# A change to a kernel

A Trainium2 kernel in raw Bass. Each change is traced through the code before it is run; then its result is given, and at the end why.

## The inputs

From the reference program:

~~~python
D_MODEL = 1024
BATCH = 1
SEQ = 128
DEPTH = 1
DEC_BATCH = 1
DEC_SEQ = 1024
PAST_LEN = 128
GRID_W = 64
HEAD_DIM = 64
ATTN_WIDTH = D_MODEL // 2
N_HEADS = ATTN_WIDTH // HEAD_DIM
N_KV_HEADS = max(N_HEADS // 4, 1)
Q_PER_KV = N_HEADS // N_KV_HEADS
KV_WIDTH = N_KV_HEADS * HEAD_DIM
CONV_WIDTH = D_MODEL - ATTN_WIDTH
CONV_K = 3
WINDOW = 128
BLOCK = 128
ROPE_BASE = 10000.0
AXIS_DIM = HEAD_DIM // 2
N_FREQ = AXIS_DIM // 2
N_GROUPS = 4
EXPERTS_PER_GROUP = 8
N_EXPERTS = N_GROUPS * EXPERTS_PER_GROUP
TOP_K = 2
D_EXPERT = D_MODEL // 4
IN_WIDTH = ATTN_WIDTH + 2 * KV_WIDTH + 3 * CONV_WIDTH
EPS = 1e-6
NEG = -1e30
SCALE = HEAD_DIM ** -0.5
kernel_name = "hybrid_swa_shortconv_hmoe_diffusion_step"
_drawn_inputs = setup_inputs
def setup_inputs(seed: int = 0) -> dict:
    key = jax.random.key(seed)
    ks = jax.random.split(key, 32)
    f32 = jnp.float32
    def nrm(k, shape, scale):
        return jax.random.normal(k, shape, f32) * scale
    L, D = DEPTH, D_MODEL
    return {
        "x_prompt": nrm(ks[0], (BATCH, SEQ, D), 1.0),
        "x_sample": nrm(ks[1], (DEC_BATCH, DEC_SEQ, D), 1.0),
        "cache_k": nrm(ks[2], (DEC_BATCH, DEPTH, PAST_LEN, N_KV_HEADS, HEAD_DIM), 1.0),
        "cache_v": nrm(ks[3], (DEC_BATCH, DEPTH, PAST_LEN, N_KV_HEADS, HEAD_DIM), 1.0),
        "c": nrm(ks[4], (DEC_BATCH, D), 1.0),
        "c_ctx": nrm(ks[5], (D,), 1.0),
        "w_mod": nrm(ks[6], (L, D, 6 * D), 0.5 * D ** -0.5),
        "b_mod": nrm(ks[7], (L, 6 * D), 0.02),
        "norm1_g": 1.0 + nrm(ks[8], (L, D), 0.02),
        "w_in": nrm(ks[9], (L, D, IN_WIDTH), D ** -0.5),
        "conv_w": nrm(ks[10], (L, CONV_K, CONV_WIDTH), CONV_K ** -0.5),
        "conv_b": nrm(ks[11], (L, CONV_WIDTH), 0.02),
        "sink": nrm(ks[12], (L, N_HEADS), 0.5),
        "attn_out_g": 1.0 + nrm(ks[13], (L, ATTN_WIDTH), 0.02),
        "conv_out_g": 1.0 + nrm(ks[14], (L, CONV_WIDTH), 0.02),
        "w_o": nrm(ks[15], (L, ATTN_WIDTH + CONV_WIDTH, D), (ATTN_WIDTH + CONV_WIDTH) ** -0.5),
        "norm2_g": 1.0 + nrm(ks[16], (L, D), 0.02),
        "w_coarse": nrm(ks[17], (L, D, N_GROUPS), D ** -0.5),
        "b_coarse": nrm(ks[18], (L, N_GROUPS), 0.01),
        "w_fine": nrm(ks[19], (L, D, N_EXPERTS), D ** -0.5),
        "b_fine": nrm(ks[20], (L, N_EXPERTS), 0.01),
        "w_gate": nrm(ks[21], (L, N_EXPERTS, D, D_EXPERT), D ** -0.5),
        "w_up": nrm(ks[22], (L, N_EXPERTS, D, D_EXPERT), D ** -0.5),
        "w_down": nrm(ks[23], (L, N_EXPERTS, D_EXPERT, D), D_EXPERT ** -0.5),
        "final_g": 1.0 + nrm(ks[24], (D,), 0.02),
    }
def setup_inputs(seed=0):
    import zlib
    import numpy as np
    out = dict(_drawn_inputs(seed))
    spreads = {}
    factors = {'norm1_g': 3.063,
     'conv_b': 8.0,
     'sink': 64.0,
     'attn_out_g': 8.0,
     'conv_out_g': 5.815,
     'norm2_g': 3.738,
     'b_coarse': 6.193,
     'b_fine': 8.0,
     'final_g': 8.106,
     'cache_k': 8.0,
     'cache_v': 8.0}
    for name, (base, spread) in spreads.items():
        noise = np.random.default_rng([zlib.crc32(name.encode()), seed]).standard_normal(out[name].shape)
        drawn = base * np.exp(spread * noise) if base else spread * noise
        out[name] = __import__('jax').numpy.asarray(drawn.astype(out[name].dtype))
    for name, factor in factors.items():
        out[name] = (out[name] * factor).astype(out[name].dtype)
    return out
~~~

## The kernel

This version passes the check below. Parts that the changes do not touch are left out, as marked.

~~~python
import concourse.bass as bass
from concourse import mybir
from contextlib import ExitStack
import numpy as np
P = 128
D = 1024
KD = D // P
N_LAT, N_CTX = 1024, 128
T = N_LAT + N_CTX
NT = T // P
NB = N_LAT // P
HD = 64
# ... lines 13 to 16 left out
GROUPS, PER_GROUP = 4, 8
NE = GROUPS * PER_GROUP
TOPK = 2
FE = 256
NROUTE = GROUPS + NE
IN_CHUNKS = 3 * CG + QG + 2
MODS = 12
# ... lines 24 to 26 left out
NEG = -1e30
# ... lines 28 to 30 left out
def build(nc, a):
    F32, F32R = mybir.dt.float32, mybir.dt.float32r
    I32, U32 = mybir.dt.int32, mybir.dt.uint32
# ... lines 34 to 37 left out
    def allocator(stack, side="left"):
        def sb(name, shape, dt=F32):
            return stack.enter_context(nc.sbuf_tensor(name, shape, dt, side=side))
        return sb
    def sem(name):
        return root.enter_context(nc.semaphore(name))
    early = []
    def sem_early(name):
        early.append(nc.alloc_semaphore(name))
        return early[-1]
    class Chain:
        def __init__(self, eng, name):
            self.eng, self.sem, self.count = eng, sem(name), 0
        def link(self, ins):
            ins.then_inc(self.sem, 1)
            self.count = self.count + 1
            self.eng.wait_ge(self.sem, self.count)
    def spread(ap, n):
        return ap.unsqueeze(2).to_broadcast([ap.shape[0], ap.shape[1], n])
    def at(ap, start, n):
        return ap[:, start:start + n] if isinstance(start, int) else ap[:, ds(start, n)]
    def raw(ap):
# ... lines 60 to 65 stand in the diff
        ident = sb("ident", [P, P])
# ... lines 67 to 74 stand in the diff
        slot_id = sb("slot_id", [P, P])
        er = sb("er", [P, 2, NE])
        ones = sb("ones", [P, P])
        eps_col = sb("eps_col", [P, 1])
        chain = Chain(None, "s_chain")
        s_const = sem("s_const")
        s_ident = sem("s_ident")
        s_fill = sem("s_fill")
        stack24 = ExitStack()
        sb24 = allocator(stack24)
        cat = sb24("cat", [P, KD, T])
        HALF, FC = KD // 2 * 2 * FE, FE // P
        LATER = [("slotf", [P, TOPK, NT], F32), ("entry", [P, TOPK, NT, 2, NE], F32),
                 ("tab", [P, NE], I32), ("tabg", [P, NE], I32), ("gtab", [P, NE], F32),
                 ("of_ctx", [P, NE], F32), ("tabacc", [P, 2 * NE], F32), ("count", [P, 1], I32),
                 ("gu_lo", [P, 3, 2, HALF], F32R), ("w_d", [P, 3, FC * D], F32)]
        def later_buffers(stack, suffix=""):
            return [allocator(stack)(name + suffix, shape, dt) for name, shape, dt in LATER]
        with ExitStack() as same:
            slotf, entry, tab, tabg, gtab, of_ctx, tabacc, count, gu_lo, w_d = later_buffers(same)
        with ExitStack() as same:
            for name, shape, dt in LATER[:8]:
                allocator(same)(name + "_y", shape, dt)
            yt = allocator(same)("yt", [P, NT, TOPK, D])
        with ExitStack() as same:
# ... lines 100 to 107 stand in the diff
            wmh = allocator(same)("wmh", [P, 2, 4 * T])
        h_hi = sb12("h_hi", [P, KD, T], F32R)
# ... lines 110 to 119 stand in the diff
        s_gemv = sem_early("s_gemv")
        s_modp = sem_early("s_modp")
        s_mcol = sem_early("s_mcol")
        s_s1 = sem_early("s_s1")
        s_std = sem_early("s_std")
        s_sq = sem_early("s_sq")
        s_rs = sem_early("s_rs")
        s_xn = sem_early("s_xn")
        s_xT = sem_early("s_xT")
        s_kept = sem_early("s_kept")
        s_keptd = sem_early("s_keptd")
        s_hm = sem_early("s_hm")
        s_hhi = sem_early("s_hhi")
        s_hlo = sem_early("s_hlo")
# ... lines 134 to 141 left out
        s_modp2 = sem("s_modp2")
# ... lines 143 to 161 left out
        with ExitStack() as st:
# ... lines 163 to 172 left out
            selcol = sb2("selcol", [P, 2])
# ... lines 174 to 189 left out
            NEXTRA = MODS - 4
# ... lines 191 to 194 left out
            with nc.Block() as block:
                @block.sync
                def _(sp):
# ... lines 198 to 221 left out
                    rows_in(2)
# ... lines 223 to 233 stand in the diff
                    first_slice(3)
# ... lines 235 to 237 left out
                    for n in range(2, IN_CHUNKS):
# ... lines 239 to 241 left out
                        if n == 12:
                            sp.wait_ge(s_gemv2, NEXTRA)
# ... lines 244 to 247 left out
                    sp.dma_start(a["new_k"], nat[:, 0:P]).then_inc(s_kvout, 16)
# ... lines 249 to 254 stand in the diff
                    act.wait_ge(s_fill, 2)
# ... lines 256 to 266 left out
                    def high(n):
# ... lines 268 to 270 left out
                        act.activation(w_hi[n % 2][:], w_raw[n % 2][:], ACT.Copy).then_inc(s_whi, 1)
# ... lines 272 to 314 left out
                    for n in range(NCONV, IN_CHUNKS + 1):
                        if n + 1 < IN_CHUNKS:
                            high(n + 1)
                        if n > NCONV:
# ... lines 319 to 326 left out
                            act.activation(groups(work[0][:]), banks((n - 1) % 2),
                                           ACT.Copy).then_inc(s_raw, 1)
                @block.vector
                def _(dve):
                    dve.memset(c_pad[:], 0.0).then_inc(s_fill, 1)
# ... lines 332 to 339 stand in the diff
                        dve.reciprocal(ssq[b][:, 0:1], ssq[b][:, 1:2]).then_inc(s_rs, 1)
# ... lines 341 to 343 left out
                        dve.tensor_scalar(xn[b][:], xs[:, t, :], ssq[b][:, 0:1], None,
                                          ALU.mult).then_inc(s_xn, 1)
                    def low(n):
                        dve.wait_ge(s_whi, n + 1)
                        dve.tensor_tensor(w_lo[n % 2][:], w_raw[n % 2][:], raw(w_hi[n % 2][:]),
                                          ALU.subtract).then_inc(s_wlo, 1)
# ... lines 350 to 366 left out
                    def h_low(k):
# ... lines 368 to 374 left out
                        dve.tensor_tensor(h_lo[:, k, :], h_now[:], raw(h_hi[:, k, :]),
                                          ALU.subtract).then_inc(s_hlo, 1)
                    norm(0)
# ... lines 378 to 389 stand in the diff
                    dve.wait_ge(s_kept, 5)
# ... lines 391 to 401 left out
                    for k in range(4, KD):
# ... lines 403 to 410 stand in the diff
                        if n % 3:
                            low(n)
                        if n - 2 < NEXTRA:
                            keep_slice(n - 2)
                        if n % 3 == 2:
                            dve.wait_ge(s_xin, g + 1)
                            dve.wait_ge(s_proj, n)
                            dve.tensor_tensor(groups(u_sb[:]), banks((n - 1) % 2),
                                              groups(xin_sb[:]), ALU.mult).then_inc(s_taken, 1)
# ... lines 420 to 461 left out
                    for part, blocks in enumerate([range(0, 4), range(4, 8), range(8, 9)]):
                        dve.wait_ge(s_turned, part + 2)
                        first, nb = blocks[0], len(blocks)
                        src = PS[:, 6 + (part + 1) % 2, 0:nb * P].rearrange("p (b n) -> p b n", n=P)
                        dve.tensor_copy(v_nat[:, first:first + nb, :], src).then_inc(s_nat, 1)
                @block.tensor
                def _(pe):
# ... lines 469 to 510 left out
                    def slice_sum(m):
                        pe.wait_ge(s_wmb, 16 * (m + 1))
                        if m:
                            pe.wait_ge(s_modp2, m)
# ... lines 515 to 523 left out
                    mod_sum(0, 4)
# ... lines 525 to 531 stand in the diff
                    mod_cols(1, 6)
# ... lines 533 to 618 left out
        with ExitStack() as st:
# ... lines 620 to 640 left out
            with nc.Block() as block:
                @block.sync
                def _(sp):
                    sp.dma_start(neg_sink[:], a["sink"].to_broadcast([P, H])).then_inc(s_sink, 16)
                    sp.dma_start(band[:], a["band"]).then_inc(s_sink, 16)
                    for c in range(KD):
                        if c >= 2:
                            sp.wait_ge(s_wolo, c - 1)
                        sp.dma_start(wo_raw[c % 2][:], a["w_o"][c]).then_inc(s_wo[c % 2], 16)
                @block.gpsimd
                def _(pool):
                    for c in range(KD):
                        pool.wait_ge(s_wo[c % 2], 16 * (c // 2 + 1))
                        if c:
                            pool.wait_ge(s_wolo, c)
                        pool.tensor_scalar(wo_g[:], wo_raw[c % 2][:], out_g[:, c:c + 1], 1.0,
                                           ALU.mult, ALU.mult).then_inc(s_wog, 1)
                        pool.wait_ge(s_wog, c + 1)
                        pool.tensor_scalar(wo_hi[:, c, :], wo_g[:], 1.0, 1.0, ALU.mult,
                                           ALU.mult).then_inc(s_wohi, 1)
                        pool.wait_ge(s_wohi, c + 1)
                        pool.tensor_tensor(wo_lo[:, c, :], wo_g[:], raw(wo_hi[:, c, :]),
                                           ALU.subtract).then_inc(s_wolo, 1)
                @block.scalar
                def _(act):
                    def weigh(m, v):
                        b, slot, q = m // QG, 2 * (m % QG) + v, 2 * m + v
                        wide = chunks_of(b) * P
                        act.wait_ge(s_masked, q + 1)
                        if q >= 4:
                            act.wait_ge(s_pT, q - 3)
                        if b >= 2:
                            act.wait_ge(s_inv, b - 1)
                        act.activation(probs[q % 4][:, 0:wide + 1], scores[:, slot, 0:wide + 1],
                                       ACT.Exp, bias=neg_max[:, slot:slot + 1], scale=-1.0,
                                       accum_out=total[:, b % 2, slot:slot + 1]).then_inc(s_exp, 1)
                    def take(m):
                        b, j, n = m // QG, m % QG, chunks_of(m // QG)
                        act.wait_ge(s_pT, 2 * m + 1)
                        if b >= 2:
                            act.wait_ge(s_pv, b - 1)
                        act.activation(pT[b % 2][:, 0:n, 0, j, :], PS[:, 4, 0:n * P].rearrange(
                            "p (c q) -> p c q", q=P), ACT.Copy).then_inc(s_pTs[0], 1)
                    def take_inv(b):
                        act.wait_ge(s_spread, b + 1)
                        if b:
                            act.wait_ge(s_o, b)
                        act.activation(inv_row[:], PS[:, 7, :], ACT.Copy).then_inc(s_spreadout, 1)
                    for s in range(NSTEP + 4):
                        if 2 <= s < NSTEP + 2:
                            take(s - 2)
                        if s < NSTEP:
                            weigh(s, 0)
                            weigh(s, 1)
                        if s % QG == 3 and s >= QG:
                            take_inv(s // QG - 1)
                @block.vector
                def _(dve):
# ... lines 699 to 747 left out
                def _(pe):
# ... lines 749 to 815 left out
        stack23.close()
# ... lines 817 to 824 stand in the diff
# ... lines 825 to 857 left out
        s_wgu = [[sem(f"s_wgu{i}_{h}") for h in range(2)] for i in range(3)]
        s_wd = [sem(f"s_wd{i}") for i in range(3)]
        nc.clear_and_free_semaphores(early)
        with ExitStack() as st:
            sb4 = allocator(st, "right")
            with ExitStack() as same:
                allocator(same, "right")("below_xrows", [P, 3 * D])
                xrows = allocator(same, "right")("xrows", [P, 3, D])
            rows = sb4("rows", [P, 2, 3, D])
# ... lines 867 to 872 left out
            w_rt = sb4("w_rt", [P, KD, P // 2])
# ... lines 874 to 880 stand in the diff
            erm = sb4("erm", [P, 2, NE])
            cmax, csum, grp, v0, v1, ex, e01 = [sb4(f"per_tile{i}", [P, NT]) for i in range(7)]
            gates = sb4("gates", [P, TOPK, NT])
# ... lines 884 to 896 left out
            halves = (lambda ap: ap.rearrange("p (a n) -> p a n", a=2))
# ... lines 898 to 903 left out
            with nc.Block() as block:
                @block.sync
                def _(sp):
                    def load_gu(n, h):
                        sp.dma_start(w_gu[:, n % 3, h, :], a["w_gu"][n, h]
# ... lines 909 to 918 stand in the diff
                        sp.dma_start(xt[b][:], a["x_all"][:, t, :] if isinstance(t, int) else
                                     a["x_all"][:, ds(t, 1), :].rearrange("p a n -> p (a n)")).then_inc(s_xt[b], 16)
# ... lines 921 to 928 stand in the diff
                    sp.dma_start(before[:], a["before"]).then_inc(s_p5, 16)
                    sp.dma_start(row_id[:], a["row_id"]).then_inc(s_p5, 16)
                    sp.dma_start(slot_id[:], a["slot_id"]).then_inc(s_p5, 16)
                    for t in range(NT - 1):
                        if t + 2 < NT:
                            load(t + 2, t % 2)
                        store(t, t % 2)
                    sp.wait_ge(s_main, NT)
                    for n in range(3):
                        load_gu(n, 0)
                        load_gu(n, 1)
                        if n < 2:
                            load_d(n)
                    sp.wait_ge(s_h2out[0], 16 * 5)
                    sp.wait_ge(s_h2out[1], 16 * 4)
                @block.gpsimd
                def _(pool):
                    pool.memset(w_rt[:], 0.0).then_inc(s_clear4, 1)
                    def fold(t):
                        pool.wait_ge(s_csq, t + 1)
                        pool.sem_inc(s_fold, 1)
                        four = csq[:].rearrange("p (g c) n -> p g c n", g=2)
                        pool.tensor_tensor(four[:, :, 0:2, :], four[:, :, 0:2, :],
                                           four[:, :, 2:4, :], ALU.add).then_inc(s_folded, 1)
                    fold(0)
                    with pool.Fori(1, NT) as t:
                        fold(t)
                    pool.wait_ge(s_h2, NB)
                    pool.memset(xrows[:], 0.0).then_inc(s_xclear, 1)
                @block.scalar
                def _(act):
# ... lines 960 to 1017 left out
                def _(dve):
                    def low(t, b):
# ... lines 1020 to 1022 left out
                        dve.tensor_tensor(cat_lo[b][:], tile(cat, t), raw(cat_hi[b][:]),
                                          ALU.subtract).then_inc(s_clo, 1)
                    def group_rs(t):
                        dve.wait_ge(s_gstd, t + 1)
# ... lines 1027 to 1041 stand in the diff
                        g1, sh2, s2 = rows[:, c, 0, :], rows[:, c, 1, :], rows[:, c, 2, :]
# ... lines 1043 to 1045 left out
                        dve.scalar_tensor_tensor(halves(mix[:]), CONV_BANKS, grs[:, 1:2],
# ... lines 1047 to 1057 stand in the diff
                        if not last:
# ... lines 1059 to 1069 left out
                        dve.tensor_tensor(h2[b][:], h2[b][:], sh2, ALU.add).then_inc(s_h2, 1)
# ... lines 1071 to 1147 left out
                    def add_table(b):
# ... lines 1149 to 1152 left out
                        else:
                            dve.wait_ge(s_tabread, b)
                            dve.tensor_tensor(tabacc[:], PS[:, 7, TABLE:TABLE + 2 * NE], tabacc[:],
                                              ALU.add).then_inc(s_tabread, 1)
                    def meanwhile(t):
# ... lines 1158 to 1168 left out
                            place(t - 4, 2, t - 4)
# ... lines 1170 to 1182 stand in the diff
                    dve.wait_ge(s_logit, 8)
# ... lines 1184 to 1193 left out
                    dve.tensor_copy(count[:], countf[:]).then_inc(s_count, 1)
# ... lines 1195 to 1205 left out
                    dve.tensor_tensor(gtab[:], PS[:, 7, TABLE + NE:TABLE + 2 * NE],
                                      tabacc[:, NE:2 * NE], ALU.add).then_inc(s_tab, 1)
                    dve.tensor_scalar(of_ctx[:], tot[:], float(TOPK * N_LAT), None, ALU.is_gt
# ... lines 1209 to 1221 stand in the diff
                            pe.wait_ge(s_gstd, t)
# ... lines 1223 to 1259 left out
                    def body(t, b, first=False, last=False):
# ... lines 1261 to 1267 left out
                        if t in (4, 6, 8):
# ... lines 1269 to 1274 stand in the diff
                            turn(t - 1, 1 - b)
# ... lines 1276 to 1284 left out
                    def table(b, placed, t0, n, at0):
                        pe.wait_ge(s_match, placed)
                        for k in range(TOPK):
                            for i in range(n):
                                last = pe.matmul(
                                    PS[:, 7, TABLE:TABLE + 2 * NE], match[:, k, at0 + i, :],
# ... lines 1291 to 1303 stand in the diff
                    route(7)
# ... lines 1305 to 1307 left out
                    pe.wait_ge(s_logit, NT)
# ... lines 1309 to 1318 stand in the diff
        s_gx = [sem(f"s_gx{i}") for i in range(3)]
# ... lines 1320 to 1344 left out
        LAP = (NE + 2) // 3
        DVE_SUMS = (0, 4)
        PE_SUMS = [t for t in range(NT) if t not in DVE_SUMS]
        with ExitStack() as st:
            later_buffers(st, "_held")
            sb6 = allocator(st, "right")
            g2row = sb6("g2row", [P, 2, D])
            fg = sb6("fg", [P, D])
            with ExitStack() as same:
                match = allocator(same, "right")("match", [P, TOPK, NT, P])
            sb6("xrows_again", [P, 3, D])
            gu_hi = sb6("gu_hi", [P, 2, 2, HALF], F32R)
# ... lines 1357 to 1379 left out
            def halves(ap):
                return ap.rearrange("p (a n) -> p a n", a=2)
            def banked(ap):
                return ap.rearrange("p (a k) n -> p a (k n)", a=2)
            with nc.Block() as block:
                @block.sync
                def _(sp):
                    def load_gu(n, h):
                        sp.dma_start(w_gu[:, n % 3, h, :], a["w_gu"][n, h]
# ... lines 1389 to 1395 stand in the diff
                            for h in range(2):
                                sp.wait_ge(s_gu, 2 * n + h + 1)
                                load_gu(n + 3, h)
                        if 1 <= n and n + 2 < NE:
                            sp.wait_ge(s_down, n)
                            load_d(n + 2)
                    def one_round(r):
                        def one_expert(e, m):
                            sp.wait_ge(s_odone, m + 1)
                            sp.dma_start(w_gu[:, 0, :, :],
                                         a["w_gu"][ds(e, 1)].rearrange("a h p n -> p (a h) n")
                                         ).then_inc(s_wgu[0][0], 16)
                            sp.dma_start(w_d[:, 0, :],
                                         a["w_down"][ds(e, 1)].rearrange("a p n -> (a p) n")
                                         ).then_inc(s_wd[0], 16)
                        each_expert(sp, r, one_expert)
                        sp.wait_ge(s_odone, NE * r + NE + 1)
                        sp.sem_inc(s_pass, 1)
                    overflow(sp, one_round)
                    for b in range(2):
                        sp.wait_ge(s_out[b], 16 * NE // 2)
                    for t in range(NT):
                        sp.dma_start(yt[:, t, :, :].rearrange("p k n -> p (k n)"),
                                     y_rows[2 * t * P:2 * (t + 1) * P, :].rearrange(
                                         "(p k) n -> p (k n)", k=TOPK)).then_inc(s_yt[t], 16)
                    for t in range(NT):
                        sp.wait_ge(s_fin, t + 1)
                        sp.dma_start(a["y_all"][t * P:(t + 1) * P, :], yt[:, t, 0, :]
                                     ).then_inc(s_store, 16)
                    sp.wait_ge(s_store, 16 * NT)
                @block.gpsimd
                def _(pool):
# ... lines 1428 to 1477 left out
                def _(act):
# ... lines 1479 to 1495 left out
                    def turned(n):
# ... lines 1497 to 1499 left out
                        act.activation(aT[:, n % 2, :, :], PS[:, 2, n % 2 * FE:n % 2 * FE + FE]
# ... lines 1501 to 1509 stand in the diff
                    xhigh(1)
# ... lines 1511 to 1550 left out
                def _(dve):
# ... lines 1552 to 1576 left out
                    def out(n):
                        dve.wait_ge(s_blend, n + 1)
                        dve.wait_ge(s_down, n + 1)
                        dve.tensor_tensor(halves(yrows[:, n % 2, :]), PS[:, 5:7, :],
                                          halves(yrows[:, n % 2, :]), ALU.mult).then_inc(s_y, 1)
# ... lines 1582 to 1585 left out
                    def read_table(done):
                        dve.wait_ge(s_tabps, done + 2)
                        dve.tensor_scalar(empty[:], PS[:, 7, 0:NE], 0.0, float(BIG), ALU.is_equal,
                                          ALU.mult).then_inc(s_empty, 1)
                        dve.wait_ge(s_empty, done)
                        dve.scalar_tensor_tensor(tab[:], PS[:, 7, 0:NE], -1.0, empty[:], ALU.add,
                                                 ALU.add).then_inc(s_tab, 1)
                        dve.wait_ge(s_tab, 4 * done - 3)
                        dve.tensor_scalar(tabg[:], tab[:], 1, None, ALU.logical_shift_right
                                          ).then_inc(s_tab, 1)
# ... lines 1596 to 1611 stand in the diff
                        if n + 1 < NE:
# ... lines 1613 to 1661 left out
                    def combine(t):
                        x, first = yt[:, t, 0, :].rearrange("p (k n) -> p k n", k=KD), None
                        if t in DVE_SUMS:
                            dve.wait_ge(s_yt[t], 16)
                            dve.tensor_tensor(yt[:, t, 0, :], yt[:, t, 0, :], yt[:, t, 1, :],
                                              ALU.add).then_inc(s_dsum, 1)
# ... lines 1668 to 1675 left out
                    def finish(t):
                        dve.wait_ge(s_fstd, t + 1)
                        dve.reciprocal(fss[:, t, 2:3], fss[:, t, 1:2]).then_inc(s_fr, 1)
# ... lines 1679 to 1685 stand in the diff
                        if t:
                            finish(t - 1)
                    finish(NT - 1)
                @block.tensor
                def _(pe):
                    def turn_x(n):
                        pe.wait_ge(s_gx[n % 3], 16 * (n // 3 + 1))
# ... lines 1693 to 1736 left out
                    def table():
                        for k in range(TOPK):
                            for t in range(NT):
                                last = pe.matmul(
                                    PS[:, 7, 0:2 * NE], match[:, k, t, :],
# ... lines 1742 to 1754 stand in the diff
                        if n == 0:
# ... lines 1756 to 1765 left out
                    def one_round(r):
                        pe.wait_ge(s_match, 2 * r + 10)
                        table()
                        def one_expert(e, m):
                            pe.wait_ge(s_gx[0], 16 * LAP + 16 * m + 16)
# ... lines 1771 to 1801 left out
                    for t in PE_SUMS:
# ... lines 1803 to 1805 left out
                        for half in range(2):
                            for k in range(TOPK):
                                last = pe.matmul(PS[:, 2 * (t % 4) + half, :], ident[:],
                                                 yt[:, t, k, half * 512:half * 512 + 512],
                                                 start=k == 0, stop=k == TOPK - 1)
                        last.then_inc(s_sum, 1)
        stack24.close()
def kernel(**inputs):
    from concourse import bacc
    from concourse.bass_utils import run_bass_kernel_spmd
    x = {k: np.asarray(v) for k, v in inputs.items()}
# ... lines 1817 to 1849 left out
    free, before, after = np.zeros((P, P)), np.where(m >= q, 0, NEG), np.where(m <= q, 0, NEG)
    band = np.concatenate([free, before, free, after, free, free, after], axis=1).astype(f)
    selcol = np.zeros((P, 2), f)
# ... lines 1853 to 1859 stand in the diff
    w_gu = np.concatenate([x["w_gate"][0].reshape(NE, P, KD, FE),
                           x["w_up"][0].reshape(NE, P, KD, FE)], axis=3)
    w_gu = w_gu.reshape(NE, P, 2, KD * FE).transpose(0, 2, 1, 3)
    erow = np.stack([np.arange(NE), np.arange(NE) // PER_GROUP]).astype(f)
    arrays = {
# ... lines 1865 to 1870 left out
        "sink": x["sink"].reshape(KV, QG).T.reshape(1, H), "norm2_g": x["norm2_g"], "final_g": x["final_g"][None],
        "w_route": np.concatenate([x["w_coarse"][0], x["w_fine"][0]], 1).reshape(P, KD, NROUTE),
        "b_route": np.concatenate([x["b_coarse"], x["b_fine"]], axis=1),
# ... lines 1874 to 1880 stand in the diff
    arrays = {f"in_{k}": np.ascontiguousarray(v) for k, v in arrays.items()}
    nc = bacc.Bacc("TRN2", target_bir_lowering=False, num_devices=1)
    a = {k[3:]: nc.dram_tensor(k, v.shape, mybir.dt.from_np(v.dtype), kind="ExternalInput").ap()
# ... lines 1884 to 1891 left out
~~~

## The check

Each version is built for the chip and then run in the instruction-level simulator with its race detector on. The run must end, and the outputs must be finite and agree with the reference within bounds. A version can fail by a data race, a semaphore race, a deadlock, NaN or inf, wrong values, a read of memory that it has not written, or a refusal by the build. The simulator fills memory that was never written with NaN and refuses most reads of bytes that still belong to an earlier tile.

## Change 1, to the kernel above

~~~diff
--- before.py
+++ after.py
@@ -60,6 +60,9 @@
         return ap.bitcast(F32)
     h2_rows = nc.dram_tensor("h2_rows", (T, D), F32, kind="Internal").ap()
     y_rows = nc.dram_tensor("y_rows", (T * TOPK, D), F32, kind="Internal").ap()
+    mod_parts = nc.dram_tensor("mod_parts", (4, 2, 4 * D), F32, kind="Internal").ap()
+    mod_rows = nc.dram_tensor("mod_rows", (2, 3 * D), F32, kind="Internal").ap()
+    mod_g2 = nc.dram_tensor("mod_g2", (1, 2 * D), F32, kind="Internal").ap()
     with root:
         sb = allocator(root)
         PS = root.enter_context(nc.psum_tensor("PS", [P, 8, 512], F32))
@@ -67,8 +70,6 @@
         consts = sb("consts", [P, 32])
         norm1_col, conv_w, conv_b, out_g = (consts[:, 0:8], consts[:, 8:20], consts[:, 20:24],
                                             consts[:, 24:32])
-        selrow = sb("selrow", [P, 2, P])
-        modG2 = sb("modG2", [P, D])
         logits = sb("logits", [P, NT, NROUTE])
         before = sb("before", [P, P])
         row_id = sb("row_id", [P, TOPK, NT])
@@ -100,8 +101,6 @@
             for name, shape, dt in LATER[:8]:
                 allocator(same)(name + "_w", shape, dt)
             w_gu = allocator(same)("w_gu", [P, 3, 2, HALF])
-        stack_mod = ExitStack()
-        modB = allocator(stack_mod)("modB", [P, 3 * D])
         stack12 = ExitStack()
         sb12 = allocator(stack12)
         with ExitStack() as same:
@@ -110,10 +109,18 @@
         with ExitStack() as same:
             xs = allocator(same)("xs", [P, NT, D])
         h_lo = sb12("h_lo", [P, KD, T], F32R)
+        mods = sb12("mods", [P, 4 * D])
+        fold = sb12("fold", [P, 2, 4, 32])
+        folded = sb12("folded", [P, 2, 32])
+        norm2_fold = sb12("norm2_fold", [P, 32])
         c_pad = sb12("c_pad", [P, KD, 32])
         wm = sb12("wm", [P, KD, 512])
         s_mod_bias = sem("s_mod_bias")
         s_cvec = sem_early("s_cvec")
+        s_parts = sem_early("s_parts")
+        s_foldin = sem_early("s_foldin")
+        s_folding = sem_early("s_folding")
+        s_modrows = sem_early("s_modrows")
         s_cpad = sem_early("s_cpad")
         s_xload = [sem_early(f"s_xload{i}") for i in range(3)]
         s_wm = [sem_early(f"s_wm{i}") for i in range(3)]
@@ -223,11 +230,9 @@
                     first_slice(1)
                     sp.dma_start(consts[:, 0:32], a["percol"]).then_inc(s_const, 16)
                     sp.dma_start(selcol[:], a["selcol"]).then_inc(s_const, 16)
-                    sp.dma_start(selrow[:], a["selrow"]).then_inc(s_const, 16)
-                    sp.wait_ge(s_fill, 6)
+                    sp.wait_ge(s_fill, 5)
                     sp.dma_start(modA[0:2, :], a["b_mod"][:, 0:2 * D]).then_inc(s_mod_bias, 16)
-                    sp.dma_start(modB[0:2, :], a["b_mod"][:, 2 * D:5 * D]).then_inc(s_mod_bias, 16)
-                    sp.dma_start(modG2[0:2, :], a["b_mod"][:, 5 * D:]).then_inc(s_mod_bias, 16)
+                    sp.dma_start(mods[0:2, :], a["b_mod"][:, 2 * D:]).then_inc(s_mod_bias, 16)
                     chunk(0)
                     chunk(1)
                     first_slice(2)
@@ -249,6 +254,39 @@
                     sp.dma_start(a["new_v"], v_nat[:, NB, :]).then_inc(s_kvout, 16)
                     sp.wait_ge(s_ctx, 32)
                     sp.wait_ge(s_kvout, 32)
+                @block.gpsimd
+                def _(pool):
+                    pool.wait_ge(s_modp2, NEXTRA)
+                    for c in range(2):
+                        pool.dma_start(mod_parts[:, c, :], mods[c:P:32, :]).then_inc(s_parts, 16)
+                    pool.wait_ge(s_parts, 32)
+                    for c in range(2):
+                        pool.dma_start(fold[:, c, :, :], mod_parts[:, c, :].rearrange(
+                            "j (q n) -> q j n", n=32)).then_inc(s_foldin, 16)
+                    pool.dma_start(norm2_fold[64:96, :], a["norm2_g"].rearrange(
+                        "a (q n) -> (a q) n", n=32)).then_inc(s_foldin, 16)
+                    pool.wait_ge(s_foldin, 48)
+                    pool.tensor_tensor(fold[:, :, 0:2, :], fold[:, :, 0:2, :], fold[:, :, 2:4, :],
+                                       ALU.add).then_inc(s_folding, 1)
+                    pool.wait_ge(s_folding, 1)
+                    pool.tensor_tensor(folded[:], fold[:, :, 0, :], fold[:, :, 1, :],
+                                       ALU.add).then_inc(s_folding, 1)
+                    pool.wait_ge(s_folding, 2)
+                    gain = norm2_fold[64:96, :].unsqueeze(1).to_broadcast([32, 2, 32])
+                    pool.tensor_tensor(fold[64:96, :, 2, :], folded[64:96, :, :], gain,
+                                       ALU.mult).then_inc(s_folding, 1)
+                    pool.wait_ge(s_folding, 3)
+                    pool.tensor_tensor(folded[64:96, :, :], fold[64:96, :, 2, :], gain,
+                                       ALU.add).then_inc(s_folding, 1)
+                    pool.tensor_tensor(folded[96:P, 1, :], folded[96:P, 1, :], folded[96:P, 0, :],
+                                       ALU.subtract).then_inc(s_folding, 1)
+                    pool.wait_ge(s_folding, 5)
+                    for c in range(2):
+                        pool.dma_start(mod_rows[c, :].rearrange("(q n) -> q n", n=32),
+                                       folded[0:96, c, :]).then_inc(s_modrows, 16)
+                        pool.dma_start(mod_g2[0, c * D:(c + 1) * D].rearrange("(q n) -> q n", n=32),
+                                       folded[96:P, c, :]).then_inc(s_modrows, 16)
+                    pool.wait_ge(s_modrows, 64)
                 @block.scalar
                 def _(act):
                     act.wait_ge(s_cvec, 16)
@@ -332,8 +370,7 @@
                     dve.memset(eps_col[:], EPS).then_inc(s_fill, 1)
                     dve.memset(ones[:], 1.0).then_inc(s_fill, 1)
                     dve.memset(modA[:], 0.0).then_inc(s_fill, 1)
-                    dve.memset(modB[:], 0.0).then_inc(s_fill, 1)
-                    dve.memset(modG2[:], 0.0).then_inc(s_fill, 1)
+                    dve.memset(mods[:], 0.0).then_inc(s_fill, 1)
                     def norm(t):
                         b = t % 2
                         dve.wait_ge(s_std, t + 1)
@@ -378,12 +415,12 @@
                     for t in range(1, NT, 2):
                         norm(t)
                         if t == 7:
-                            dve.wait_ge(s_mod_bias, 48)
+                            dve.wait_ge(s_mod_bias, 32)
                             mod_row(0, 4)
                         norm(t + 1)
                         keep(t)
                     mod_row(1, 5)
-                    dve.wait_ge(s_const, 48)
+                    dve.wait_ge(s_const, 32)
                     low(0)
                     scales(0)
                     dve.wait_ge(s_s1, 4)
@@ -403,8 +440,7 @@
                         h_low(k)
                     def keep_slice(m):
                         dve.wait_ge(s_gemv2, m + 1)
-                        dst = modB[:, m * 512:m * 512 + 512] if m < 6 \
-                            else modG2[:, (m - 6) * 512:(m - 5) * 512]
+                        dst = mods[:, m * 512:m * 512 + 512]
                         dve.tensor_tensor(dst, PS[:, 6, :], dst, ALU.add).then_inc(s_modp2, 1)
                     for n in range(2, NCONV):
                         g = n // 3
@@ -525,7 +561,7 @@
                     turn(5)
                     turn(6)
                     mod_sum(1, 5)
-                    pe.wait_ge(s_const, 48)
+                    pe.wait_ge(s_const, 32)
                     mod_cols(0, 6)
                     turn(7)
                     turn(8)
@@ -817,8 +853,7 @@
         s_p4 = sem("s_p4")
         s_p5 = sem("s_p5")
         s_clear4 = sem("s_clear4")
-        s_row = sem("s_row")
-        s_rowout = sem("s_rowout")
+        s_rows = sem("s_rows")
         s_xt = [sem(f"s_xt{i}") for i in range(2)]
         s_csq = sem("s_csq")
         s_fold = sem("s_fold")
@@ -874,7 +909,6 @@
             b_rt = sb4("b_rt", [P, NROUTE])
             att = sb4("att", [P, D])
             mix = sb4("mix", [P, D])
-            norm2 = mix
             gstd = sb4("gstd", [P, 2])
             grs = sb4("grs", [P, 2])
             xss = sb4("xss", [P, 3])
@@ -909,10 +943,6 @@
                                      ).then_inc(s_wgu[n % 3][h], 16)
                     def load_d(n):
                         sp.dma_start(w_d[:, n % 3, :], a["w_down"][n]).then_inc(s_wd[n % 3], 16)
-                    sp.dma_start(norm2[:], a["norm2_g"].to_broadcast([P, D])).then_inc(s_p4, 16)
-                    sp.dma_start(b_rt[:], a["b_route"].to_broadcast([P, NROUTE])).then_inc(s_p4, 16)
-                    sp.wait_ge(s_clear4, 1)
-                    sp.dma_start(w_rt[:, :, 0:NROUTE], a["w_route"]).then_inc(s_p4, 16)
                     def load(t, b):
                         if later(t, 2):
                             sp.wait_ge(s_x2, t - 1)
@@ -921,8 +951,17 @@
                     def store(t, b):
                         sp.wait_ge(s_h2, t + 1)
                         sp.dma_start(h2_rows[ds(t * P, P), :], h2[b][:]).then_inc(s_h2out[b], 16)
+                    def spread_rows(c):
+                        sp.dma_start(rows[:, c, :, :].rearrange("p v n -> p (v n)"),
+                                     mod_rows[c:c + 1, 0:3 * D].to_broadcast([P, 3 * D])
+                                     ).then_inc(s_rows, 16)
                     load(0, 0)
+                    spread_rows(0)
                     load(1, 1)
+                    sp.dma_start(b_rt[:], a["b_route"].to_broadcast([P, NROUTE])).then_inc(s_p4, 16)
+                    sp.wait_ge(s_clear4, 1)
+                    sp.dma_start(w_rt[:, :, 0:NROUTE], a["w_route"]).then_inc(s_p4, 16)
+                    spread_rows(1)
                     sp.dma_start(er[:], a["erow"].rearrange("a e -> (a e)").unsqueeze(0)
                                  .to_broadcast([P, 2 * NE]).rearrange("p (a e) -> p a e", a=2)
                                  ).then_inc(s_p5, 16)
@@ -1027,15 +1066,6 @@
                         if later(t):
                             dve.wait_ge(s_comb, t)
                         dve.reciprocal(grs[:], gstd[:]).then_inc(s_grs, 1)
-                    def row(r):
-                        c, v, half = r // 6, r // 2 % 3, slice(r % 2 * 512, r % 2 * 512 + 512)
-                        dve.wait_ge(s_row, r + 1)
-                        src, dst = PS[:, 4 + r % 2, :], rows[:, c, v, half]
-                        if v < 2:
-                            dve.tensor_copy(dst, src).then_inc(s_rowout, 1)
-                        else:
-                            dve.scalar_tensor_tensor(dst, src, 1.0, norm2[:, half], ALU.add,
-                                                     ALU.mult).then_inc(s_rowout, 1)
                     def body(t, b, c, pair, first=False, last=False):
                         if not last:
                             low(t + 1, 1 - b)
@@ -1047,11 +1077,14 @@
                                                  halves(att[:]), ALU.mult, ALU.add
                                                  ).then_inc(s_comb, 1)
                         dve.wait_ge(s_comb, t + 1)
+                        dve.wait_ge(s_rows, 16 * (c + 1))
                         dve.tensor_tensor(mix[:], mix[:], g1, ALU.mult).then_inc(s_gm, 1)
                         dve.wait_ge(s_xt[b], 16 * (pair + 1))
                         dve.wait_ge(s_gm, t + 1)
                         dve.tensor_tensor(tile(cat, t), chunks(mix[:]), chunks(xt[b][:]),
                                           ALU.add).then_inc(s_x2, 1)
+                        if t == 2:
+                            dve.wait_ge(s_p4, 32)
                         if later(t, 2):
                             logit(t - 2)
                         meanwhile(t)
@@ -1170,13 +1203,7 @@
                         if t == 7:
                             add_table(0)
                     low(0, 0)
-                    dve.wait_ge(s_p4, 48)
-                    for r in range(6):
-                        row(r)
                     group_rs(0)
-                    for r in range(6, 12):
-                        row(r)
-                    dve.wait_ge(s_rowout, 12)
                     for t in range(NT):
                         body(t, t % 2, t // NB, t // 2, first=t == 0, last=t == NT - 1)
                     logit(7)
@@ -1209,13 +1236,6 @@
                                       ).then_inc(s_tab, 1)
                 @block.tensor
                 def _(pe):
-                    def row(r):
-                        c, v, n = r // 6, r // 2 % 3, r % 2 * 512
-                        if r >= 2:
-                            pe.wait_ge(s_rowout, r - 1)
-                        pe.matmul(PS[:, 4 + r % 2, :], selrow[:, c, :],
-                                  modB[:, v * D + n:v * D + n + 512],
-                                  start=True, stop=True).then_inc(s_row, 1)
                     def sums(t):
                         pe.wait_ge(s_folded, t + 1)
                         if later(t):
@@ -1269,6 +1289,8 @@
                             prefix((t - 4) // 2, t - 4, 2)
                         if t in (6, 8):
                             table((t - 6) // 2, t - 4, t - 6, 2, t - 6)
+                        if t == 2:
+                            pe.wait_ge(s_p4, 32)
                         if t >= 2:
                             route(t - 2)
                         if not first:
@@ -1291,13 +1313,7 @@
                                     entry[:, k, t0 + i, :, :].rearrange("p a e -> p (a e)"),
                                     start=k == 0 and i == 0, stop=k == TOPK - 1 and i == n - 1)
                         last.then_inc(s_tabps, 1)
-                    for r in range(6):
-                        row(r)
                     sums(0)
-                    for r in range(6, 12):
-                        row(r)
-                    pe.wait_ge(s_rowout, 12)
-                    pe.wait_ge(s_p4, 48)
                     for t in range(NT):
                         body(t, t % 2, first=t == 0, last=t == NT - 1)
                     pe.wait_ge(s_within, 3)
@@ -1309,10 +1325,8 @@
                     prefix(3, 6, 3)
                     table(2, 8, 4, 5, 0)
         stack34.close()
-        stack_mod.close()
         s_pass = sem("s_pass")
-        s_row7 = sem("s_row7")
-        s_row7out = sem("s_row7out")
+        s_g2row = sem("s_g2row")
         s_p7 = sem("s_p7")
         s_hi = sem("s_hi")
         s_lo = sem("s_lo")
@@ -1389,7 +1403,10 @@
                                      ).then_inc(s_wgu[n % 3][h], 16)
                     def load_d(n):
                         sp.dma_start(w_d[:, n % 3, :], a["w_down"][n]).then_inc(s_wd[n % 3], 16)
+                    sp.wait_ge(s_gx[0], 16)
                     load_d(2)
+                    sp.dma_start(g2row[:].rearrange("p c n -> p (c n)"),
+                                 mod_g2.to_broadcast([P, 2 * D])).then_inc(s_g2row, 16)
                     sp.dma_start(fg[:], a["final_g"].to_broadcast([P, D])).then_inc(s_p7, 16)
                     for n in range(NE):
                         if n + 3 < NE:
@@ -1501,9 +1518,6 @@
                                        .rearrange("p (c n) -> p c n", c=FC), ACT.Copy
                                        ).then_inc(s_aT, 1)
                     high(0, 0)
-                    act.wait_ge(s_row7, 1)
-                    act.activation(halves(g2row[:, 0, :]), PS[:, 3:5, :], ACT.Copy
-                                   ).then_inc(s_row7out, 1)
                     high(0, 1)
                     xhigh(0)
                     high(1, 0)
@@ -1596,16 +1610,12 @@
                         dve.tensor_copy(gtab[:], PS[:, 7, NE:2 * NE]).then_inc(s_tab, 1)
                         dve.tensor_scalar(of_ctx[:], PS[:, 7, 0:NE], float(TOPK * N_LAT), None,
                                           ALU.is_gt).then_inc(s_tab, 1)
-                    dve.wait_ge(s_row7, 2)
-                    dve.wait_ge(s_row7out, 1)
-                    dve.tensor_tensor(halves(g2row[:, 1, :]), PS[:, 5:7, :], halves(g2row[:, 0, :]),
-                                      ALU.subtract).then_inc(s_row7out, 1)
                     low(0, 0)
                     low(0, 1)
                     xlow(0)
                     low(1, 0)
                     xlow(1)
-                    dve.wait_ge(s_row7out, 2)
+                    dve.wait_ge(s_g2row, 16)
                     for n in range(NE):
                         if n >= 2:
                             out(n - 2)
@@ -1679,7 +1689,6 @@
                         dve.wait_ge(s_fr, t + 1)
                         dve.scalar_tensor_tensor(yt[:, t, 0, :], yt[:, t, 0, :], fss[:, t, 2:3],
                                                  fg[:], ALU.mult, ALU.mult).then_inc(s_fin, 1)
-                    dve.wait_ge(s_row7out, 2)
                     dve.wait_ge(s_p7, 16)
                     for t in range(NT):
                         combine(t)
@@ -1742,13 +1751,6 @@
                                     entry[:, k, t, :, :].rearrange("p a e -> p (a e)"),
                                     start=k == 0 and t == 0, stop=k == TOPK - 1 and t == NT - 1)
                         last.then_inc(s_tabps, 1)
-                    for c in range(2):
-                        for half in range(2):
-                            last = pe.matmul(PS[:, 3 + 2 * c + half, :], selrow[:, c, :],
-                                             modG2[:, half * 512:half * 512 + 512],
-                                             start=True, stop=True)
-                        last.then_inc(s_row7, 1)
-                    pe.wait_ge(s_row7out, 2)
                     turn_x(0)
                     for n in range(NE):
                         gate_up(n, 0)
@@ -1853,7 +1855,6 @@
     for j in range(4):
         for c in range(2):
             selcol[32 * j + c, c] = 1
-    selrow = np.repeat(selcol[:, :, None], P, axis=2)
     row_id = ((np.arange(NT)[None, None, :] * P + np.arange(P)[:, None, None]) * TOPK
               + np.arange(TOPK)[None, :, None] + 1).astype(f)
     slot_id = np.tile(np.arange(P, dtype=f), (P, 1))
@@ -1874,7 +1875,7 @@
         "w_gu": w_gu,
         "w_down": x["w_down"][0].reshape(NE, P, FE // P * D),
         "ident": np.eye(P, dtype=f), "rope_rot": rot, "cos": cos, "sin": sin, "band": band,
-        "before": (m > q).astype(f), "selcol": selcol, "selrow": selrow, "row_id": row_id,
+        "before": (m > q).astype(f), "selcol": selcol, "row_id": row_id,
         "slot_id": slot_id, "erow": erow,
     }
     outs = {"y_all": (T, D), "new_k": (P, P), "new_v": (P, P)}
~~~

### Trace

1. The diff, in order.
 - New DRAM tensors `mod_parts` (4,2,4096), `mod_rows` (2,3072), `mod_g2` (1,2048).
 - `selrow` (1 KiB), `modG2` (4 KiB) and `modB` (12 KiB, own stack) go. `mods` (16 KiB), `fold`, `folded`, `norm2_fold` come on `sb12`, with four early semaphores.
 - SP in the first block: one bias load into `mods[0:2]`; `s_fill` 6→5, `s_mod_bias` 48→32, `s_const` 48→32 on DVE and PE.
 - New Pool program: `s_parts`, `s_foldin`, `s_folding`, `s_modrows`.
 - DVE: one memset, and `keep_slice` writes `mods`.
 - Phase 4: `s_row`/`s_rowout` become `s_rows`. Row matmuls through banks 4 and 5 go; `spread_rows(c)` loads `rows[:, c]`. `s_p4` 48→32, waited at `t == 2`.
 - `stack_mod` goes. Phase 6: `g2row` comes by DMA on `s_g2row`; `s_row7`, `s_row7out` and banks 3 to 6 row work go; SP waits `s_gx[0]`. Host `selrow` goes.

2. Fill and bias counts. DVE increments `s_fill` for `c_pad`, `eps_col`, `ones`, `modA`, `mods`: five, matching `sp.wait_ge(s_fill, 5)`. Two bias loads give 32, waited in full before `mod_row(0, 4)` and so before any `keep_slice`. `percol` and `selcol` give 32 on `s_const`. All three are full totals.

3. Does `mods` hold what the Pool reads? `keep_slice(m)` covers `m*512 : m*512+512`, m = 0..7, which is 0..4096. `NEXTRA` is 12 − 4 = 8 and `pool.wait_ge(s_modp2, NEXTRA)` asks for all eight. The memset covers 128 partitions, the bias is in rows 0 and 1, and `b_mod[:, 2*D:]` is 4096 wide. Rows `c:P:32` are c, c+32, c+64, c+96: the positions set by `selcol[32 * j + c, c] = 1`. Dim 0 carries that step, as the DMA partition rule requires.

4. Fold arithmetic. The load gives `fold[q, c, j, n] = part[j, c, 32q+n]`, shape [128, 4, 32] on both sides. `s_parts` reaches 32 from two DMAs before these are issued; `s_foldin` reaches 48 from three. First add: j 0,1 += j 2,3; second: j 0 + j 1. Partition q 0..31 is g1, 32..63 sh2, 64..95 scale, 96..127 g2. Scale becomes s·gain + gain = (1+s)·gain, as the removed `scalar_tensor_tensor` did. `folded[96:P, 1]` minus `[96:P, 0]` matches the removed `ALU.subtract`. All operands are SBUF, legal for Pool.

5. Are the Pool steps ordered? Add 1 is waited at 1, add 2 at 2, the product at 3. The last two touch partitions 64..95 and 96..127, disjoint, and are waited together at 5. Stores use 96·32 = 3072 and 32·32 = 1024 per c; four DMAs make 64, waited in full before the Block ends. No uncovered read was found.

6. Phase 4 rows, SP side. The new order is `load(0, 0)`, `spread_rows(0)`, `load(1, 1)`, the `b_rt` load, `sp.wait_ge(s_clear4, 1)`, the `w_rt` load, `spread_rows(1)`. Both spreads end in `.then_inc(s_rows, 16)`. DVE waits `dve.wait_ge(s_rows, 16 * (c + 1))`: at t = 0..7, c = 0, threshold 16; at t = 8, c = 1, threshold 32.
 Question: can threshold 16 be met before `rows[:, 0]` has landed? That needs increments of the second spread to count while the first is in flight. The only SP wait between them is `s_clear4`, raised by `pool.memset(w_rt[:], 0.0)`, which depends on no row load. The two loads are therefore in flight together.

7. What that means for the semaphore. The Trainium skill's DMA page says the count is raised by independently finishing SDMA engines, and that completion is not FIFO per issuing queue. It names this case: two DMAs in flight on one semaphore let a wait for the first pass with contributions from the second. With a [128, 3072] destination all 16 engines take part. Suppose 12 engines of spread 0 and 4 of spread 1 have posted: `s_rows` is 16, while a quarter of `rows[:, 0]` is not confirmed. DVE at t = 0 then reads `g1 = rows[:, 0, 0, :]`. Threshold 32 is safe, since it needs both. Threshold 16 is met by different sets of increments.

8. Does another wait of DVE's close it? Before `s_rows`, body 0 waits on `s_comb` and on group and matmul work fed by `cat`. None of these follow from spread 0 landing. `s_xt[0]` is waited after the `g1` multiply and is another DMA. Nothing printed makes SP wait for `s_rows` ≥ 16 before it issues `spread_rows(1)`. The suspicion stands. Elsewhere the kernel separates such loads: `s_xt[b]` per buffer, `s_wo[c % 2]`, `s_wgu[i][h]`, `s_yt[t]` per tile.

9. The other phase 4 changes. `s_p4` gets 32 from `b_rt` and `w_rt`. DVE waits 32 at t = 2 before `logit(0)`, PE waits 32 before `route(0)`: first uses, full totals. `norm2 = mix` vanishes with its reader. The `h2` reads of `sh2`, `s2` follow the same `s_rows` wait and share its fault.

10. Layout. `modB` stood where `cat` ends, over the same bytes as `slotf` and `entry` (72 + 4608 bytes). With it gone, whatever the left side holds in phases 3 and 4 moves down 12 KiB. Whether that puts `wo_hi` under `entry`, which is written during phase 4, depends on allocation lines left out. This is a possible data race, not provable here. Phase 1 growth from these stacks is 17·1024 + 384 against 17·1024 bytes, only 384.

11. Phase 6. `mod_g2.to_broadcast([P, 2*D])` fills `g2row` as [P, 2, 1024]; `s_g2row` has one DMA and one threshold of 16, waited by DVE before the expert loop. `s_p7` remains a single load. `sp.wait_ge(s_gx[0], 16)` waits on the first gather, issued by Pool; its lines are left out, and no printed line ties it to this SP wait.

12. Weighing. The fold arithmetic and counts hold. The `s_rows` threshold of 16 is ambiguous on any schedule, because no ordering stands between the two spreads, and it is met at body 0, before any `entry` write could matter. The forecast is a semaphore race on `s_rows`, with the layout clash second.

Verdict before the run: it fails with a semaphore race (chance of passing: 12 in 100).

### Result

The version failed with a semaphore race.

~~~text
SemaphoreRace: DVE (I-4086) waits for semaphore $172 s_rows >= 16, which can be met by SP (I-3830) (incremented it to 16) and also by SP (I-3835) (incremented it to 32): on hardware the wait may pass after either.
~~~

## Trying a fix

Step 7 found it: I-4086 is DVE's `s_rows >= 16`; I-3830 and I-3835 are `spread_rows(0)` and `spread_rows(1)`. Each spread needs its own semaphore, which costs no SP wait. Step 10's likely clash of `wo_hi` and `entry` is mended by putting `mods` where `modB` stood.

~~~diff
--- before.py
+++ after.py
@@ -102,4 +102,6 @@
                 allocator(same)(name + "_w", shape, dt)
             w_gu = allocator(same)("w_gu", [P, 3, 2, HALF])
+        stack_mod = ExitStack()
+        mods = allocator(stack_mod)("mods", [P, 4 * D])
         stack12 = ExitStack()
         sb12 = allocator(stack12)
@@ -110,5 +112,4 @@
             xs = allocator(same)("xs", [P, NT, D])
         h_lo = sb12("h_lo", [P, KD, T], F32R)
-        mods = sb12("mods", [P, 4 * D])
         fold = sb12("fold", [P, 2, 4, 32])
         folded = sb12("folded", [P, 2, 32])
@@ -854,5 +855,5 @@
         s_p5 = sem("s_p5")
         s_clear4 = sem("s_clear4")
-        s_rows = sem("s_rows")
+        s_rows = [sem(f"s_rows{i}") for i in range(2)]
         s_xt = [sem(f"s_xt{i}") for i in range(2)]
         s_csq = sem("s_csq")
@@ -955,5 +956,5 @@
                         sp.dma_start(rows[:, c, :, :].rearrange("p v n -> p (v n)"),
                                      mod_rows[c:c + 1, 0:3 * D].to_broadcast([P, 3 * D])
-                                     ).then_inc(s_rows, 16)
+                                     ).then_inc(s_rows[c], 16)
                     load(0, 0)
                     spread_rows(0)
@@ -1078,5 +1079,5 @@
                                                  ).then_inc(s_comb, 1)
                         dve.wait_ge(s_comb, t + 1)
-                        dve.wait_ge(s_rows, 16 * (c + 1))
+                        dve.wait_ge(s_rows[c], 16)
                         dve.tensor_tensor(mix[:], mix[:], g1, ALU.mult).then_inc(s_gm, 1)
                         dve.wait_ge(s_xt[b], 16 * (pair + 1))
@@ -1326,4 +1327,5 @@
                     table(2, 8, 4, 5, 0)
         stack34.close()
+        stack_mod.close()
         s_pass = sem("s_pass")
         s_g2row = sem("s_g2row")
~~~

Each `s_rows[c]` gets one DMA of 16, so its wait has one source. Two semaphores replace the removed `s_row` and `s_rowout`. With `mods` before `stack12`, the phase 1 total stays; in phases 3 and 4 the left side has 4 KiB more than with `modB`, against 5 KiB freed by `selrow` and `modG2`. The main risk is a second fault that the first one hid, such as the `s_gx[0]` wait, whose gathers are left out. Chance of passing: 80 in 100.

The patched version passed the check.

The run confirms that the patched version passes in the simulator; it was not run on a chip. The two semaphores cure the fault and let both spreads be in flight together. They are one cure, not the only one: issuing the second spread only after the first has landed would also make the wait at 16 sound. Moving `mods` guessed at left-out lines: no run tested either hunk alone, so the clash of `wo_hi` and `entry` is not proven. That move takes back the removal of `stack_mod` and holds 16 KiB until `stack34` closes.

## Why change 1 failed

The deciding rule, from the Trainium skill's DMA page, is one semaphore per load in flight: when several loads in flight raise one semaphore and nothing orders their increments, a wait on it shows that a given one has landed only at their full count. Before the change no DMA filled `rows`. PE raised `s_row` once per matmul, each from the third on waiting for `s_rowout`, and DVE waited for all twelve copies. A chip could be harmed: the page reports stale partitions observed on trn2 with this pattern. This kernel was not run there.

The trace in hindsight. The forecast was right, by the real cause. Steps 6 to 8 decided it.

Step 10 says left-side contents move "down 12 KiB". The removed `selrow`, `modG2` and `modB` total 1,024 + 4,096 + 12,288 = 17,408 bytes; 12 KiB is only the shift relative to `cat`.

Step 10's layout clash rested on left-out allocations, and the results do not settle it: the patched version also put a 16 KiB `mods` where `modB` stood. Step 12's remark about `entry` writes and step 11's `s_gx[0]` doubt also rested on left-out lines. The patched version passed with the Pool fold's instructions unchanged; that agrees with steps 3 to 5, in the simulator only.

To carry over. When several DMAs raise one semaphore, check every wait below its full total: such a wait is sound only if each increment that it does not count is ordered after the wait, or after the increments that it counts. Otherwise the partial threshold does not show that the earlier load landed.
